# A change to a kernel

A Trainium2 kernel in Tile. Each change is traced through the code before it is run; then its result is given, and at the end why.

## The inputs

From the reference program:

~~~python
D_MODEL = 1024
BATCH = 1
SEQ = 512
DEPTH = 1
CHUNK = 64
D_MIX = D_MODEL
HEAD_DIM = 64
ATT_WIDTH = 3 * D_MIX // 8
ATT_HEADS = ATT_WIDTH // HEAD_DIM
ATT_PAST_CHUNKS = 8
ATT_BAND = (ATT_PAST_CHUNKS + 1) * CHUNK
REL_CLIP = 128
ML_WIDTH = 3 * D_MIX // 8
ML_HEADS = ML_WIDTH // HEAD_DIM
CONV_WIDTH = 4
GLA_WIDTH = D_MIX - ATT_WIDTH - ML_WIDTH
GLA_HEADS = 4
GLA_DV = GLA_WIDTH // GLA_HEADS
GLA_DK = GLA_DV // 2
GLA_KW = GLA_HEADS * GLA_DK
GLA_RANK = 16
GLA_TAU = 16.0
IN_SPLITS = (ATT_WIDTH, ATT_WIDTH, ATT_WIDTH, ATT_WIDTH,
             ML_WIDTH, ML_WIDTH, ML_WIDTH, ML_WIDTH, ML_HEADS, ML_HEADS, ML_WIDTH,
             GLA_KW, GLA_KW, GLA_WIDTH, GLA_RANK, GLA_WIDTH)
D_IN = sum(IN_SPLITS)
EPS = 1e-6
NEG = -1e30
MLA_HEADS = 8
QK_NOPE_DIM = 64
QK_ROPE_DIM = 32
QK_HEAD_DIM = QK_NOPE_DIM + QK_ROPE_DIM
V_HEAD_DIM = 64
Q_LORA_RANK = 256
KV_LORA_RANK = 128
ROPE_THETA = 10000.0
Q_BLOCK = 128
MLA_OUT = MLA_HEADS * V_HEAD_DIM
RWKV_HEADS = 8
def setup_inputs(seed=0):
    out = dict(first_inputs(seed))
    for name, value in second_inputs(seed + 1).items():
        if name != "x":
            out[name + "_2"] = value
    return out
def setup_inputs(seed=0):
    import zlib
    import numpy as np
    out = dict(_drawn_inputs(seed))
    spreads = {}
    factors = {'b_alpha': 2.772,
     'rel_bias': 7.004,
     'q_norm_g_2': 3.966,
     'kv_norm_g_2': 3.301,
     'mla_out_g_2': 4.472,
     'rwkv_w2_2': 8.0,
     'rwkv_a0_2': 4.002,
     'rwkv_a2_2': 4.034,
     'rwkv_k_k_2': 8.0,
     'rwkv_k_a_2': 5.991,
     'rwkv_gn_g_2': 6.605,
     'rwkv_gn_b_2': 7.302,
     'router_b_2': 3.964,
     'exp_b1_2': 8.0,
     'exp_b2_2': 6.427,
     'ln2_g_2': 2.809,
     'ln2_b_2': 2.863}
    for name, (base, spread) in spreads.items():
        noise = np.random.default_rng([zlib.crc32(name.encode()), seed]).standard_normal(out[name].shape)
        drawn = base * np.exp(spread * noise) if base else spread * noise
        out[name] = __import__('jax').numpy.asarray(drawn.astype(out[name].dtype))
    for name, factor in factors.items():
        out[name] = (out[name] * factor).astype(out[name].dtype)
    return out
~~~

## The kernel

This version passes the check below. Parts that the changes do not touch are left out, as marked.

~~~python
import numpy as np
from contextlib import ExitStack
from types import SimpleNamespace
import concourse.bass as bass
from concourse import mybir
F32 = mybir.dt.float32
F32R = mybir.dt.float32r
I32 = mybir.dt.int32
U32 = mybir.dt.uint32
U8 = mybir.dt.uint8
AF = mybir.ActivationFunctionType
OP = mybir.AluOpType
AX = mybir.AxisListType
PSUM = bass.MemoryType.PSUM
P = 128
S = 512
NT = S // P
NI = 2 * NT
D = 1024
KD = D // P
# ... lines 21 to 25 left out
TOPK = 4
# ... lines 27 to 29 left out
PLACES = [0] + [r for pair in zip(range(17, E), range(2, 17)) for r in pair]
# ... lines 31 to 51 left out
def constants():
# ... lines 53 to 56 left out
    pairs = lambda s: ((t // s % 2 == 0) & (u // s == t // s + 1)).astype(np.float32)
    half = lambda m, s, j: m.reshape(P, 64 // s, 2, s)[:, :, j].reshape(P, 64)
    gm = [half(pairs(s), s, 1) for s in LEVELS]
    gm.append(((t // LEVELS[-1] == u // LEVELS[-1]) & (t <= u)).astype(np.float32))
# ... lines 61 to 71 left out
    for n, sz in enumerate((16, 32)):
        xy[:, 2 * n + 1] = half(pairs(sz), sz, 1)
        xy[:, 2 * n] = half(pairs(sz).T, sz, 0)
    c["xymask"] = xy
    c["dblk"] = np.ascontiguousarray((t // 16 == np.arange(8)[None, :]).astype(np.float32))
    c["eye16"] = np.broadcast_to(np.eye(16, dtype=np.float32).reshape(1, 256), (P, 256)).copy()
# ... lines 78 to 80 left out
    hs = np.zeros((P, 2), np.float32)
    hs[:64, 0] = 1.0
    hs[64:, 1] = 1.0
    c["hsel"] = hs
    c["bd2"] = np.kron(np.eye(2), np.ones((64, 64))).astype(np.float32)
# ... lines 86 to 89 left out
    c["invf"] = np.broadcast_to((10000.0 ** (-np.arange(0, 32, 2, dtype=np.float64) / 32)).astype(np.float32), (P, 16)).copy()
    return c
class K:
    def __init__(self, tc, nc, I, ctx):
        self.tc, self.nc, self.I, self.ctx = tc, nc, I, ctx
        self.uid = 0
    def pool(self, name, bufs=1, space=None, ctx=None, side=None):
        kw = {} if space is None else {"space": space}
        if side is not None:
            kw["side"] = side
        if space is not bass.MemoryType.DRAM:
            kw["reuse_waits"] = "tile"
        return (ctx or self.ctx).enter_context(self.tc.tile_pool(name=name, bufs=bufs, **kw))
    def t(self, pool, shape, dt=F32, tag=None, bufs=None):
        self.uid += 1
        kw = {}
        if tag is not None:
            kw["tag"] = tag
        if bufs is not None:
            kw["bufs"] = bufs
        return pool.tile(list(shape), dt, name=f"{tag or 't'}_{self.uid}", **kw)
    def unit(self, src, nk, n, parts=None, after=(), gain=None):
        nc = self.nc
        assert nk * n <= self.usize
        raw = self.t(self.rawp, [P, self.usize], tag="raw")
        r = raw[:, :nk * n].rearrange("p (k n) -> p k n", k=nk)
        nc.sync.dma_start(r, src)
        if gain is not None:
            nc.gpsimd.tensor_mul(r, r, gain)
        if parts is None:
            parts = [self.t(p, [P, self.usize], F32R, tag=n_)[:, :nk * n].rearrange("p (k n) -> p k n", k=nk)
                     for p, n_ in ((self.hip, "hi"), (self.lop, "lo"))]
        hi, lo = parts
        with ExitStack() as order:
            for ins in after:
                order.enter_context(self.tc.issue_after(ins))
            nc.scalar.copy(hi, r)
# ... lines 127 to 133 left out
    def rsqrt(self, out, x, n, scale, eps):
        self.nc.vector.tensor_scalar(out=out, in0=x, scalar1=scale, scalar2=eps, op0=OP.mult, op1=OP.add)
        return self.nc.gpsimd.tensor_tensor(out=out, in0=out, in1=self.mhalf[:, :n], op=OP.pow)
    def stream(self, ctx, usize, raw, hi, lo, side="right"):
# ... lines 138 to 142 left out
def setup(k, ctx):
    nc, I = k.nc, k.I
# ... lines 145 to 156 left out
    k.ones = k.t(cp, [P, P], tag="ones")
    nc.vector.memset(k.ones, 1.0)
def transpose_split(k, psp, src, nk, hi, lo, scale=None, src_tag=None):
    nc = k.nc
    for kk in range(nk):
        ps = k.t(psp, [P, S], tag="ps")
        for t in range(NT):
            nc.tensor.transpose(ps[:, t * P:(t + 1) * P], src(t, kk), k.ident)
        evac_split(k, ps, hi[:, kk], lo[:, kk], None if scale is None else scale(kk))
def evac_split(k, ps, hi, lo, sc=None):
    nc = k.nc
    if sc is None:
        nc.scalar.copy(hi, ps)
        nc.vector.tensor_sub(lo, ps, hi)
    else:
        nc.scalar.activation(hi, ps, AF.Identity, scale=sc)
        nc.vector.scalar_tensor_tensor(out=lo, in0=ps, scalar=sc, in1=hi.bitcast(F32), op0=OP.mult, op1=OP.subtract)
def block1(k):
    nc, I, tc = k.nc, k.I, k.tc
    st = ExitStack()
    with st:
        mmp = k.pool("mm1", 4, PSUM, st)
        psp = k.pool("ps1", 3, PSUM, st)
        psb = k.pool("psb1", 1, PSUM, st)
        mctx = ExitStack()
        yp = k.pool("y1", 1, None, st)
        sm = k.pool("sm1", 2, None, st)
        y = k.t(yp, [P, NT, D], tag="y")
        w = I["w_in"].rearrange("(k p) n -> p k n", p=P)
        body = ExitStack()
        with body:
            hp = k.pool("hn1", 1, None, body)
# ... lines 189 to 202 stand in the diff
                transpose_split(k, psp, lambda t, kk: x[:, t, kk * P:(kk + 1) * P], KD, hh, hl,
                                lambda kk: k.pv[:, PV["norm_g"]][:, kk:kk + 1])
            rope_tables(k, psb)
            mod = Mod(k, k.pool("mod", 2, None, mctx, "right"), psb)
            def proj_T(c0, n, evac):
                run_all(proj_T_pieces(c0, n, evac))
            def proj_T_pieces(c0, n, evac):
                nf = n // P
                us = [k.unit(w[:, i * 4:(i + 1) * 4, c0:c0 + n], 4, n) for i in range(2)]
                pss = [k.t(mmp, [P, S], tag="mm") for _ in range(nf)]
                for i, (uh, ul) in enumerate(us):
                    for f in range(nf):
                        for j in range(4):
                            kk = i * 4 + j
                            fs = slice(f * P, (f + 1) * P)
                            k.mm3(pss[f], uh[:, j, fs], ul[:, j, fs], hh[:, kk], hl[:, kk], kk == 0, kk == KD - 1)
                            yield
                    mod.step()
                for f in range(nf):
                    evac(f, pss[f])
                    mod.step()
# ... lines 224 to 230 left out
            def proj_tok_pieces(c0, n, evac):
# ... lines 232 to 235 left out
                pss = [k.t(mmp, [P, S], tag="mm") for _ in range(NT)]
                for i, (uh, ul) in enumerate(us):
                    for t in range(NT):
                        for j in range(kc):
                            kk = i * kc + j
                            ts = slice(t * P, (t + 1) * P)
                            k.mm3(pss[t][:, :n], hh[:, kk, ts], hl[:, kk, ts], uh[:, j], ul[:, j], kk == 0, kk == KD - 1)
                        yield
                    mod.step()
                for t in range(NT):
                    evac(t, pss[t])
                    if parts == 2 and t % 2:
                        mod.step()
            ap = (k.pool("att", 1, None, body), k.pool("attw", 3, None, body))
            a = SimpleNamespace()
            with ExitStack() as c2:
                more = attention_inputs(k, a, proj_T_pieces, proj_tok_pieces, ap[0])
                gla(k, proj_T, proj_tok, psp, psb, y, c2, more)
                run_all(more)
            attention(k, a, psp, y, ap[1], mod.step)
            with ExitStack() as c2:
                ml = (k.pool("ml", 1, None, c2), k.pool("mlw", 2, None, c2))
                mlstm(k, proj_T, proj_tok, psp, psb, y, *ml, attention_gate(k, proj_tok_pieces, y, ap[1]), mod.step, early)
        mod.finish()
        mod_rows(k, mod.pool)
        mctx.close()
# ... lines 262 to 266 left out
        x = k.t(op, [P, NT, D], tag="xr")
# ... lines 268 to 271 left out
        ss = k.t(op, [P, NT, 2], tag="ss2")
# ... lines 273 to 287 left out
        def finish(ps, t, nh):
# ... lines 289 to 291 left out
            junk = k.t(ow, [P, S], tag="junk")
            nc.scalar.activation(junk, xt, AF.Square, accum_out=ss[:, t, nh:nh + 1])
            nc.vector.tensor_mul(xt, xt, fg[:, ns])
            nc.vector.bn_stats(stats[t][:, nh], xt)
            if nh:
                b2.rows(t, x[:, t], stats[t], ss[:, t], ow)
        unit = lambda i: k.unit(wo[:, i * 2:(i + 1) * 2, :S], 2, S)
        us = {i: unit(i) for i in order[:2]}
        pss = [k.t(mmp, [P, S], tag="mm") for _ in range(NT)]
        transposed(order[0])
        for n, i in enumerate(order):
            if n + 1 < len(order):
                transposed(order[n + 1])
            for t in range(NT):
                product(pss[t], t, i, us[i])
# ... lines 307 to 309 left out
        for t in range(NT):
            finish(pss[t], t, 0)
        pss = [k.t(mmp, [P, S], tag="mm") for _ in range(NT)]
        for t in range(NT):
            for i in order:
                product(pss[t], t, i, ur[i])
                if t > 1 and i == order[0]:
                    b2.inputs(t - 2, x[:, t - 2], ow, psp)
            finish(pss[t], t, 1)
# ... lines 319 to 321 left out
def silu2(k, pool, out, ps, n, tag):
    th = k.t(pool, [P, S], tag=tag)[:, :n]
    k.nc.scalar.activation(th, ps, AF.Tanh, scale=0.5)
    k.nc.vector.scalar_tensor_tensor(out=out, in0=th, scalar=1.0, in1=ps, op0=OP.add, op1=OP.mult)
def log_sigmoid(k, pool, out, x, n, rows, bias):
# ... lines 327 to 330 left out
    nc.scalar.activation(a, x, AF.Abs, bias=bias)
    nc.scalar.activation(a, a, AF.Exp, scale=-1.0)
    nc.scalar.activation(a, a, AF.Ln, bias=k.one[rows])
    nc.vector.tensor_scalar(out=m, in0=x, scalar1=bias, scalar2=0.0, op0=OP.add, op1=OP.min)
    nc.vector.tensor_sub(out, m, a)
def gla(k, proj_T, proj_tok, psp, psb, y, ctx, more):
    nc, I = k.nc, k.I
# ... lines 338 to 346 left out
    with k.tc.tile_pool(name="glam", bufs=1) as mp:
        raw = k.t(mp, [P, nm], tag="raw")
# ... lines 349 to 356 left out
    def ev_v(t, ps):
        nc.scalar.copy(v[:, t], ps[:, :256])
        nc.scalar.copy(ga[:, t], ps[:, 256:272])
# ... lines 360 to 382 left out
    def ev_qk(f, ps):
        if f == 0:
            nc.scalar.mul(q, ps, 32 ** -0.5)
        else:
            nc.scalar.copy(kt, ps)
# ... lines 388 to 394 left out
    def levels():
        for n, s in enumerate(LEVELS + (0,)):
            X = k.t(gw, [P, S], tag="X")
            if s:
# ... lines 399 to 403 left out
                nc.scalar.activation(X, X, AF.Exp)
                nc.vector.tensor_mul(Xv[:, :, 0], Xv[:, :, 0], kv[:, :, 0])
                nc.vector.tensor_mul(Xv[:, :, 1], Xv[:, :, 1], qv[:, :, 1])
                L = R = X
                second = lambda a: a.rearrange("p t (n h s) -> p t n h s", h=2, s=s)[:, :, :, 1]
                mask = masks[:, n * 64:n * 64 + 64].rearrange("p (n s) -> p n s", s=s).unsqueeze(1).to_broadcast([P, NT, 64 // s, s])
            else:
                vb = lambda a: a.rearrange("p (n s) -> p n s", s=sl)
                nc.vector.tensor_sub(vb(X), vb(bl), vb(bl)[:, :, sl // 2 - 1:sl // 2].to_broadcast([P, S // sl, sl]))
                L, R = (k.t(gw, [P, S], tag=t) for t in ("XL", "XR"))
                nc.scalar.activation(L, X, AF.Exp, scale=-1.0)
                nc.scalar.activation(R, X, AF.Exp)
                nc.vector.tensor_mul(L, L, kt)
# ... lines 417 to 419 left out
            pss = [k.t(psp if h < 3 else psb, [P, S], tag="ps") for h in range(4)]
            for i in range(NT):
                ts = slice(i * P, (i + 1) * P)
                for h, ps in enumerate(pss):
                    hs = slice(h * 32, (h + 1) * 32)
                    nc.tensor.matmul(ps[:, ts], L[hs, ts], R[hs, ts], start=True, stop=True)
            for h, ps in enumerate(pss):
                nc.vector.copy_predicated(second(att[:, h]), mask, second(ps.rearrange("p (t n) -> p t n", t=NT)))
                yield
    together([levels()], more, FILL)
    bend = b.rearrange("p (n s) -> p n s", n=NT)[:, :, P - 1:P]
    eq = k.t(gp, [P, S], tag="eq")
    nc.scalar.activation(eq, b, AF.Exp)
# ... lines 433 to 437 left out
    nc.scalar.activation(ek, ek, AF.Exp)
# ... lines 439 to 443 left out
    nc.scalar.copy(ekt, pk[:, :3 * P])
    o = k.t(gp, [P, NT, 256], tag="o")
    state = None
    for t in range(NT):
        ts = slice(t * P, (t + 1) * P)
        po = k.t(psp, [P, S], tag="ps")
        if state is not None:
            nc.tensor.matmul(po[:, :256], eq[:, ts], state, start=True, stop=False)
        for h in range(4):
            nc.tensor.matmul(po[:, h * 64:(h + 1) * 64], att[:, h, t], v[:, t, h * 64:(h + 1) * 64],
                             start=state is None, stop=state is None or h == 3)
        nc.scalar.copy(o[:, t], po[:, :256])
        if t < NT - 1:
# ... lines 457 to 460 left out
            if state is not None:
# ... lines 462 to 464 left out
def head_norm(k, pool, num, rden, G, out, nh, gain=None):
    nc = k.nc
    nv = num if len(num.shape) == 4 else num.rearrange("p t (h d) -> p t h d", h=nh)
    ss = k.t(pool, [P, NT, nh], tag="hn_ss", bufs=1)
    sf = ss.rearrange("p t h -> p (t h)")
    for t in range(NT):
        sq = k.t(pool, [P, nh, 64], tag="hn_sq")
        nc.scalar.activation(sq, nv[:, t], AF.Square)
        nc.vector.tensor_reduce(out=ss[:, t], in_=sq, axis=AX.X, op=OP.add)
    if rden is not None:
# ... lines 475 to 477 left out
    if rden is not None:
        nc.vector.tensor_mul(sf, sf, rden)
    def apply():
        for t in range(NT):
            sq = k.t(pool, [P, nh, 64], tag="hn_sq")
            nc.vector.tensor_mul(sq, nv[:, t], ss[:, t].unsqueeze(2).to_broadcast([P, nh, 64]))
            h3 = lambda a: a.rearrange("p (h d) -> p h d", h=nh)
            if gain is None:
# ... lines 486 to 490 left out
def mlstm(k, proj_T, proj_tok, psp, psb, y, mp, mw, more, step, early):
    nc, I = k.nc, k.I
    gctx = ExitStack()
# ... lines 494 to 501 left out
    nsel = k.t(mp, [38, 6, P], F32R, tag="nsel")
    nc.vector.scalar_tensor_tensor(
        out=nsel, in0=k.ident[0:38, 0:6].unsqueeze(2).to_broadcast([38, 6, P]), scalar=-1.0,
        in1=k.ident[0:38, 32:38].unsqueeze(2).to_broadcast([38, 6, P]), op0=OP.mult, op1=OP.subtract)
    def ev_o(t, ps):
        nc.scalar.copy(gate[:, t, 0:6], ps[:, 384:390])
        nc.scalar.copy(gate[:, t, 32:38], ps[:, 390:396])
        nc.scalar.activation(A[:, t], ps[:, :384], AF.Tanh, scale=0.5)
    proj_tok(2688, 396, ev_o)
    pg = k.t(psb, [P, S], tag="ps")
# ... lines 512 to 515 left out
    zero = k.t(mw, [P, S], tag="Dt")[0:6]
# ... lines 517 to 521 left out
    M = k.t(tp, [P, S], tag="ls_a")[0:38]
# ... lines 523 to 526 left out
    Mr = k.t(mp, [38, S], F32R, tag="M")
    nc.vector.tensor_copy(Mr, M)
    nc.vector.tensor_sub(Mr[32:38], M[0:6], Mr[0:6])
    pu = k.t(psb, [P, S], tag="ps")
    for t in range(NT):
        nc.tensor.transpose(pu[:, t * 38:(t + 1) * 38], um[:, t * P:(t + 1) * P], k.ident[:38, :38])
    uT = k.t(mp, [P, NT, 38], tag="uT")
    nc.vector.tensor_copy(uT, pu[:, :NT * 38].rearrange("p (t n) -> p t n", t=NT))
    em = k.t(mp, [P, NT, 6], tag="em")
    nc.scalar.activation(em, uT[:, :, 32:38], AF.Exp, scale=-1.0)
    gctx.close()
    cw = k.t(mp, [P, 24], tag="cw")
    nc.vector.tensor_scalar_mul(cw, k.pv[:, PV["conv"]], 0.5)
    qk = k.t(mp, [P, 6, S], tag="qk")
    def conv(f0):
        def ev(f, ps):
            f = f0 + f
            c = k.t(mw, [P, S], tag="cv")
            th = k.t(mw, [P, S], tag="Dt")
            nc.scalar.activation(c, ps, AF.Identity, scale=cw[:, f * 4 + 3:f * 4 + 4])
            for j in (2, 1, 0):
                d = 3 - j
                nc.vector.scalar_tensor_tensor(out=c[:, d:], in0=ps[:, :S - d], scalar=cw[:, f * 4 + j:f * 4 + j + 1],
                                               in1=c[:, d:], op0=OP.mult, op1=OP.add)
            nc.scalar.activation(th, c, AF.Tanh)
            nc.vector.scalar_tensor_tensor(out=qk[:, f], in0=th, scalar=1.0, in1=c, op0=OP.add, op1=OP.mult)
        return ev
    for i in range(3):
        proj_T(1536 + 256 * i, 256, conv(2 * i))
    def ev_v(t, ps):
# ... lines 557 to 588 stand in the diff
    nc.vector.tensor_max(rden, rden, em)
    nc.vector.reciprocal(rden, rden)
    nc.vector.tensor_scalar_mul(gg, gg, 0.25)
    norm = head_norm(k, mw, num[:, :, :, 0:64], rden.rearrange("p t h -> p (t h)"), A, A, 6, gg)
    early(3084, 384)
    norm()
    def ev_g(t, ps):
        B = k.t(mw, [P, S], tag="cv")[:, :384]
        silu2(k, mw, B, ps[:, :384], 384, "Dt")
        nc.vector.tensor_mul(A[:, t], A[:, t], B)
    proj_tok(3084, 384, ev_g)
def attention_inputs(k, a, proj_T_pieces, proj_tok_pieces, ap):
    nc, I = k.nc, k.I
    qk = a.qk = k.t(ap, [P, 6, S], tag="qk")
    v = a.v = k.t(ap, [P, NT, 384], tag="v")
    bias = a.bias = k.t(ap, [P, 6, S], tag="bias")
    nc.scalar.dma_start(bias, I["relx"])
    for h in range(6):
        nc.gpsimd.memset(bias[0:64, h, S - 64:], NEG)
    def ev(f0):
        def e(f, ps):
            if f0 + f < 3:
                nc.scalar.mul(qk[:, f0 + f], ps, 0.125)
            else:
                nc.scalar.copy(qk[:, f0 + f], ps)
        return e
    for i in range(3):
        yield from proj_T_pieces(256 * i, 256, ev(2 * i))
    def ev_v(t, ps):
        nc.scalar.copy(v[:, t], ps[:, :384])
    yield from proj_tok_pieces(768, 384, ev_v)
# ... lines 620 to 635 stand in the diff
            nc.vector.reciprocal(st.sums, st.sums)
            nc.vector.tensor_mul(y[:, i, 0:384].rearrange("p (h d) -> p h d", h=6),
                                 st.po[:, :384].rearrange("p (h d) -> p h d", h=6),
                                 st.sums.unsqueeze(2).to_broadcast([P, 6, 64]))
    for i in range(NT):
        st = SimpleNamespace()
        for h in range(6):
            run_all(head(i, h, st))
def attention_gate(k, proj_tok_pieces, y, aw):
    nc = k.nc
    def ev_g(t, ps):
        g = k.t(aw, [P, S], tag="s")[:, :384]
        silu2(k, aw, g, ps[:, :384], 384, "pT")
# ... lines 649 to 659 stand in the diff
                                   op0=OP.add, op1=OP.max, accum_out=mx)
    nc.vector.tensor_scalar_mul(mx, mx, -scale)
    nc.scalar.activation(s[:, :L], s[:, :L], AF.Exp, bias=mx, scale=scale, accum_out=total)
    yield
    pt = k.t(psp, [P, S], tag="ps")
    for j in range(i + 1):
        nc.tensor.transpose(pt[:, j * P:(j + 1) * P], s[:, j * P:(j + 1) * P], k.ident)
    pT = k.t(pool, [P, S], tag="pT")
    nc.any.tensor_copy(pT[:, :L], pt[:, :L])
    yield
    out = out()
    for j in range(i + 1):
        nc.tensor.matmul(out, pT[:, j * P:(j + 1) * P], v(j), start=j == 0, stop=j == i)
def staggered(gens):
    cur = None
    for g in gens:
        next(g)
        yield
        if cur is not None:
            yield from cur
        cur = g
    yield from cur
def together(gens, fill=None, rate=0.0):
    gens = list(gens)
    due = 0.0
    while gens:
        n = len(gens)
        for g in list(gens):
            if next(g, gens) is gens:
                gens.remove(g)
            due += rate / n
            while due >= 1.0:
                next(fill, None)
                due -= 1.0
def run_all(gen):
    for _ in gen:
        pass
def summed(k, ps, group):
    for i, (o, a, b) in enumerate(group):
        k.nc.tensor.matmul(ps[:, o], a, b, start=i == 0, stop=i == len(group) - 1)
def bcast(k, pool, name, tag, n=None, off=0, bufs=None, eng=None):
    sl = RV[name]
    n = n or sl.stop - sl.start
    t = k.t(pool, [P, n], tag=tag, bufs=bufs)
    (eng or k.nc.scalar).dma_start(t, k.I["rv"][0:1, sl.start + off:sl.start + off + n].to_broadcast([P, n]))
    return t
# ... lines 706 to 711 stand in the diff
C3 = float(2 * np.pi - 6.28125 - np.float64(np.float32(2 * np.pi - 6.28125)))
MAGIC = 12582912.0
def rope_tables(k, psp):
    nc, I = k.nc, k.I
    k.cosn = k.t(k.cp, [P, NT, 16], tag="cosn")
    k.sinn = k.t(k.cp, [P, NT, 16], tag="sinn")
    k.cst = k.t(k.cp, [P, S], tag="cst")
    with ExitStack() as st:
        p = k.pool("rope", 1, None, st)
        pi = k.t(p, [P, NT], I32, tag="pi")
        nc.scalar.dma_start(pi, I["pos"])
        invf = k.t(p, [P, 16], tag="invf")
        nc.scalar.dma_start(invf, I["invf"])
        pf = k.t(p, [P, NT], tag="pf")
# ... lines 726 to 738 left out
        nc.scalar.activation(k.cosn, n, AF.Sin, scale=-1.0, bias=half)
# ... lines 740 to 743 left out
        ps = k.t(psp, [P, S], tag="ps")
# ... lines 745 to 747 left out
class Mod:
    def __init__(self, k, pool, psp):
        self.k, self.pool, self.psp = k, pool, psp
# ... lines 751 to 753 left out
        nc.scalar.activation(self.act, c, AF.Tanh, scale=0.5)
# ... lines 755 to 759 left out
        self.raw = []
        self.wait = 13
    def load(self):
# ... lines 763 to 767 left out
        self.raw.append(k.t(self.pool, [P, D], tag="mraw"))
        k.nc.sync.dma_start(self.raw[-1], k.I["ada_w"][kk * P:(kk + 1) * P, v * D:(v + 1) * D])
    def step(self):
        self.wait -= 1
        if self.wait > 0:
            return
        if self.wait == 0:
            for _ in range(2):
                self.load()
        elif self.todo:
            self.piece(*self.todo.pop(0))
            self.load()
    def finish(self):
        while self.todo:
            self.step()
    def piece(self, v, kk):
        k = self.k
        nc = k.nc
        raw = self.raw.pop(0)
        if kk == 0:
            self.acc = k.t(self.pool, [P, D], tag="acc", bufs=1)
# ... lines 789 to 794 left out
        ps = k.t(self.psp, [P, S], tag="ps")
        for j in range(KD):
            nc.tensor.matmul(ps[:, j:j + 1], self.acc[:, j * P:(j + 1) * P], k.ones[:, 0:1], start=True, stop=True)
# ... lines 798 to 801 left out
        if v == 5:
# ... lines 803 to 810 left out
            rows = k.t(self.pool, [P, D], tag="mraw")[:32, :P]
            nc.vector.tensor_copy(rows, ps[:32, :P])
            nc.sync.dma_start(k.modd.rearrange("v (k p) -> (v k) p", p=P), rows)
MR = {n: i for i, n in enumerate(("gt1", "sh2", "sc2", "gt2", "ln1_g", "ln1_b", "emb_g", "emb_b"))}
def mod_rows(k, pool):
    nc = k.nc
    raw = k.t(pool, [P, D], tag="mraw")
# ... lines 818 to 821 left out
    nc.sync.dma_start(b, k.I["rv"][0, RV["ada_b"].start + 2 * D:RV["ada_b"].stop].rearrange("(v p c) -> p v c", p=P, v=4))
# ... lines 823 to 833 left out
def mod_row(k, pool, name, tag, lo=0, n=D, bufs=None, eng=None):
# ... lines 835 to 840 left out
    st = k.t(pool, [P, 2, 6], tag="ln_st")
# ... lines 842 to 851 left out
class Block2:
    def __init__(self, k):
        self.k = k
        self.hctx = ExitStack()
        hp = k.pool("h2", 1, None, self.hctx, "right")
        self.hh = k.t(hp, [P, KD, S], F32R, tag="hh")
        self.hl = k.t(hp, [P, KD, S], F32R, tag="hl")
        dp = k.pool("xd", 1, bass.MemoryType.DRAM)
        self.xd = k.t(dp, [S, D], tag="xd")
        self.base = k.t(dp, [S, D], tag="base")
        self.yd = k.t(dp, [S + P, D], tag="yd")
    def rows(self, t, x, stats, ss, pool):
# ... lines 864 to 868 left out
        nc.vector.tensor_add(e[:, 0:1], ss[:, 0:1], ss[:, 1:2])
        nc.vector.tensor_scalar(out=e[:, 0:1], in0=e[:, 0:1], scalar1=LN_EPS / D, scalar2=LN_EPS * EPS, op0=OP.mult, op1=OP.add)
# ... lines 871 to 873 left out
        nc.scalar.activation(x, x, AF.Identity, scale=mv[:, 1:2], bias=e[:, 1:2])
        nc.sync.dma_start(self.xd[t * P:(t + 1) * P], x)
    def inputs(self, t, x, pool, psp):
# ... lines 877 to 885 left out
        for i in range(2):
# ... lines 887 to 892 left out
            if i:
                for j in range(4):
                    kk = i * 4 + j
                    nc.scalar.activation(h[:, j], p3[:, j], AF.Identity, scale=self.sc[:, kk:kk + 1], bias=self.sh[:, kk:kk + 1])
# ... lines 897 to 900 left out
            nc.scalar.copy(self.hh[:, ks, ts], h)
            nc.vector.tensor_sub(self.hl[:, ks, ts], h, self.hh[:, ks, ts])
    def run(self, stream, ctx, tail):
# ... lines 904 to 906 left out
        with ExitStack() as st:
            self.rwkv_setup(st)
            lat = self.lp = k.pool("mlat", 1, None, st)
            with ExitStack() as s0:
# ... lines 911 to 916 left out
                for f in range(4):
                    together([self.quarter(f), self.projections(f + 1) if f < 3 else self.mla_lat(lat)] + sub)
                    sub = [self.substitute(self.q[f - 1:f + 1])] if f % 2 else []
                next(*sub)
            self.hctx.close()
            stream.close()
            tail.setup(ctx)
            with ExitStack() as s1:
                left = st.pop_all()
                k.stream(s1, S, 2, 2, 2)
                self.po = k.pool("po", 1, PSUM, s1)
# ... lines 928 to 934 left out
                with ExitStack() as s2:
                    self.mp = k.pool("rwi", 4, None, s2)
                    together([self.invert(0), self.invert(1)] + sub, mla, RATES[0])
                    together([self.invert(2), self.invert(3)], mla, RATES[1])
                with ExitStack() as s2:
                    self.mp = k.pool("rwm", 4, None, s2)
                    together([self.chain(f) for f in range(4)], mla, RATES[2])
                    run_all(mla)
                left.close()
# ... lines 944 to 947 left out
    def residual(self, ctx):
        k = self.k
        nc = k.nc
        p = k.pool("base", 1, None, ctx)
        for nh in range(2):
            ns = slice(nh * S, (nh + 1) * S)
            eg, eb = (mod_row(k, p, n, n, nh * S, S) for n in ("emb_g", "emb_b"))
            for t in range(NT):
# ... lines 956 to 960 left out
                nc.sync.dma_start(self.base[ts, ns], x)
# ... lines 962 to 970 left out
    def proj_T(self, *c0):
# ... lines 972 to 974 left out
        pss = [k.t(self.mmp, [P, S], tag="mm") for _ in c0]
        for s in (slice(0, S // 2), slice(S // 2, S)):
            for ps, (uh, ul) in zip(pss, us):
                for kk in range(KD):
                    k.mm3(ps[:, s], uh[:, kk], ul[:, kk], self.hh[:, kk, s], self.hl[:, kk, s], kk == 0, kk == KD - 1)
        return pss
    def projections(self, f, pk=None):
# ... lines 982 to 984 left out
        for n, (c, i) in enumerate(((512, 4), (0, 0), (1024, 8))):
            ps = pk
            if n or pk is None:
# ... lines 988 to 990 left out
                for kk in range(KD):
                    k.mm3(ps, uh[:, kk], ul[:, kk], self.hh[:, kk], self.hl[:, kk], kk == 0, kk == KD - 1)
# ... lines 993 to 997 left out
    def rwkv_setup(self, ctx):
        k = self.k
        nc, I = k.nc, k.I
# ... lines 1001 to 1016 left out
        for f in range(4):
# ... lines 1018 to 1025 left out
            self.q.append(q)
        for f, q in enumerate(self.q):
            q.mb = k.t(rp, [P, NI, P], tag=f"mb{f}")
    def quarter(self, f):
        k = self.k
        q = self.q[f]
        yield from self.feature(f, q.km, q.rm)
        yield from self.removal(q)
    def mixed(self, f, ps, out):
        k = self.k
        k.nc.scalar.activation(out, ps, AF.Identity, scale=self.c["om"][:, f:f + 1])
        k.nc.vector.scalar_tensor_tensor(out=out[:, 1:], in0=ps[:, :S - 1], scalar=k.pv[:, PV["mu"]][:, f:f + 1],
                                         in1=out[:, 1:], op0=OP.mult, op1=OP.add)
    def lora(self):
# ... lines 1040 to 1060 left out
        nc.scalar.activation(self.gd, self.gd, AF.Tanh, scale=0.5)
        nc.vector.tensor_scalar(out=self.gd, in0=self.gd, scalar1=0.5, scalar2=0.5, op0=OP.mult, op1=OP.add)
        return pk
    def feature(self, f, km, rm):
# ... lines 1065 to 1072 left out
        nc.scalar.activation(sq, km, AF.Square, scale=k.pv[:, PV["k_k"]][:, f:f + 1])
# ... lines 1074 to 1076 left out
        k.nc.scalar.copy(q.vt, v3(pt))
# ... lines 1078 to 1080 left out
        for s in range(2):
            ss = slice(s * 256, s * 256 + 256)
            nc.tensor.matmul(pw[:, ss], c["wa2"][0:64, fs], self.wa[0:64, ss], start=True, stop=True)
            nc.tensor.matmul(pa[:, ss], c["wa2"][64:128, fs], self.wa[64:128, ss], start=True, stop=True)
        th = T("th")
        nc.scalar.activation(th, pw, AF.Tanh, scale=0.5, bias=c["half"][:, f:f + 1])
        ta = T("ta")
        nc.scalar.activation(ta, pa, AF.Tanh, scale=0.5, bias=c["half"][:, 4 + f:5 + f])
        yield
        pss = self.head_sums(sq)
        rn = k.t(rt, [P, 8], tag="rn")
        nc.vector.tensor_scalar_max(rn, pss[:, :8], 1e-24)
# ... lines 1093 to 1095 left out
        for t in range(NT):
            nc.vector.tensor_tensor_scan(out=cs[:, t, 1:], data0=th[:, t * P:(t + 1) * P], data1=k.ones, initial=0.0,
                                         op0=OP.add, op1=OP.add)
        pd = k.t(rt, [P, NT, P + 1], tag="pd")
        nc.scalar.activation(pd, cs, AF.Exp, scale=-CC, bias=c["shift"][:, 0:1])
# ... lines 1101 to 1106 left out
        nc.scalar.activation(ip, cs[:, :, 1:], AF.Exp, scale=CC, bias=c["shift"][:, 1:2])
        nc.scalar.activation(q.pc, cs[:, :, P], AF.Exp, scale=-CC)
# ... lines 1109 to 1113 left out
        nc.scalar.copy(h8(rh), rb)
# ... lines 1115 to 1119 left out
        for t in range(NT):
            for r in (rh, rl):
                nc.tensor.matmul(prb[:, t * P:(t + 1) * P], r[:, t * P:(t + 1) * P], k.identr, start=r is rh, stop=r is rl)
# ... lines 1123 to 1136 left out
        ps = k.t(self.psp, [P, S], tag="ps")
# ... lines 1138 to 1140 left out
    def removal(self, q):
        k = self.k
        nc, c = k.nc, self.c
        pss = [k.t(self.psp, [P, S], tag="ps") for _ in range(2)]
        for t in range(NT):
            ts = slice(t * P, (t + 1) * P)
            for a, ps in enumerate(pss):
                hs = slice(a * 64, (a + 1) * 64)
                nc.tensor.matmul(ps[:, ts], q.be[hs, ts], q.ar[hs, 0, ts], start=True, stop=True)
        for a, ps in enumerate(pss):
# ... lines 1151 to 1153 left out
        for i in range(0, NI, 4):
            X = k.t(self.rt, [P, 4, P], tag="X", bufs=1)
# ... lines 1156 to 1159 left out
    def substitute(self, qs):
# ... lines 1161 to 1164 left out
        tb = k.t(self.lp, [P, 256], tag="junk").rearrange("p (a b) -> p a b", a=16)
# ... lines 1166 to 1169 left out
        for n, q in enumerate(qs):
            nc.sync.dma_start(d1[n].rearrange("i p t -> p i t"), q.cb)
        nc.sync.dma_start(ab, flat(d1))
        for _ in range(3):
# ... lines 1174 to 1180 left out
        for n, q in enumerate(qs):
            nc.sync.dma_start(q.cb, d2[n].rearrange("i p t -> p i t"))
    def invert(self, f):
# ... lines 1184 to 1190 left out
        X = k.t(mp, [P, NI, P], tag="X")
# ... lines 1192 to 1195 left out
        for i4 in range(0, NI, 4):
# ... lines 1197 to 1199 left out
            nc.scalar.copy(X[:, i4:i4 + 4], ps.rearrange("p (a n) -> p a n", a=4))
            yield
        for s in (16, 32):
# ... lines 1203 to 1206 left out
            for i4 in range(0, NI, 4):
# ... lines 1208 to 1212 left out
                nc.scalar.copy(U, v4(pu))
# ... lines 1214 to 1223 left out
        lo, hi = slice(0, 64), slice(64, 128)
# ... lines 1225 to 1228 left out
        nc.scalar.copy(U[hi], pu[hi].rearrange("p (a n) -> p a n", a=NI))
        yield
        py = ps_of()
        for i in range(NI):
            nc.tensor.matmul(py[lo, i * 64:(i + 1) * 64], U[hi, i], Y[hi, i, hi], start=True, stop=True)
        nc.scalar.copy(Y[lo, :, hi], py[lo].rearrange("p (a n) -> p a n", a=NI))
        self.q[f].Y = Y
    def chain(self, f):
# ... lines 1237 to 1250 left out
        for t in range(NT):
            mo = k.t(mp, [P, 2, 3, P], tag="mo")
            pss = [ps_of() for _ in range(2)]
            for a, ps in enumerate(pss):
                nc.tensor.matmul(ps[:, :P], q.be[HS[a], T(t)], q.ar[HS[a], 1, T(t)], start=True, stop=True)
            for a, ps in enumerate(pss):
                nc.tensor.matmul(ps[:, P:3 * P], q.ka[HS[a], T(t)], q.ar[HS[a], :, T(t)], start=True, stop=True)
            for a, ps in enumerate(pss):
# ... lines 1259 to 1261 left out
            if t < NT - 1:
                kt = k.t(mp, [P, 2, P], tag="kt")
                ps = ps_of()
                for a, src in enumerate((q.be, q.ka)):
                    nc.tensor.transpose(ps[:, T(a)], src[:, T(t)], k.ident)
                nc.scalar.copy(kt, ps[:, :2 * P].rearrange("p (a n) -> p a n", a=2))
# ... lines 1268 to 1270 left out
            if state is not None:
                group.append((slice(0, P), q.ar[:, 0, T(t)], state))
            summed(k, pr, group)
            R = k.t(self.rp, [P, P], tag=f"cb{f}")
            nc.scalar.copy(R, pr[:, :P])
# ... lines 1276 to 1283 left out
            if t < NT - 1:
# ... lines 1285 to 1289 left out
                if state is not None:
# ... lines 1291 to 1293 left out
            po = ps_of()
            group = [(hw(a), mo[:, a, 2], q.vt[:, t, hw(a)]) for a in range(2)]
            if state is not None:
                group.append((slice(0, P), q.ar[:, 1, T(t)], state))
            summed(k, po, group + [(hw(a), mo[:, a, 0], SA[:, hw(a)]) for a in range(2)])
            nc.scalar.copy(o[:, t], po[:, :P])
# ... lines 1300 to 1339 left out
        for h, hs in enumerate(H):
            nc.scalar.activation(sq, o[:, hs], AF.Square, bias=mean[:, h:h + 1], accum_out=var[:, h:h + 1])
        k.rsqrt(var, var, 2, 1.0 / 64, GN_EPS)
        for h, hs in enumerate(H):
            nc.vector.scalar_tensor_tensor(out=o[:, hs], in0=o[:, hs], scalar=mean[:, h:h + 1], in1=A[:, hs], op0=OP.add, op1=OP.mult)
        for h, hs in enumerate(H):
            nc.vector.scalar_tensor_tensor(out=o[:, hs], in0=o[:, hs], scalar=var[:, h:h + 1], in1=B[:, hs], op0=OP.mult, op1=OP.add)
    def mla_lat(self, lp):
        k = self.k
        nc, I = k.nc, k.I
        lat = self.lat = k.t(lp, [P, NT, 416], tag="lat")
        ss = k.t(lp, [P, NT, 2], tag="ss")
        w = I["w_in_2"].rearrange("(k p) n -> p k n", p=P)
        for ch in range(2):
            cs = slice(ch * 208, (ch + 1) * 208)
            us = [k.unit(w[:, i * 4:(i + 1) * 4, cs], 4, 208) for i in range(2)]
            pss = [k.t(self.mmp, [P, S], tag="mm") for _ in range(2)]
# ... lines 1357 to 1367 left out
        for t in range(NT):
            for j, (a, b) in enumerate(((0, 256), (256, 384))):
                junk = k.t(lp, [P, 256], tag="junk")
# ... lines 1371 to 1377 left out
    def mla_proj(self, ctx):
        k = self.k
        nc, I = k.nc, k.I
# ... lines 1381 to 1383 left out
        aw = self.aw = k.pool("mlaw", 2, None, self.actx, "right")
# ... lines 1385 to 1401 left out
        ps = k.t(self.psp, [P, S], tag="ps")
# ... lines 1403 to 1413 left out
    def mla_heads(self, g):
        k = self.k
        nc, I = k.nc, k.I
        qh, ql = self.qh, self.ql
        qT = k.t(self.cp, [P, 2, S], tag="qT")
        kT = k.t(self.cp, [P, 2, S], tag="kT", bufs=1)
        uh, ul = k.unit(I["w_kv"][0:1, :, g * P:(g + 1) * P].rearrange("a p n -> p a n"), 1, P)
        ps = k.t(self.psp, [P, S], tag="ps")
# ... lines 1422 to 1434 left out
    def mla_attend(self):
        k = self.k
        nc = k.nc
        aw = self.aw
        h3 = lambda a, n: a.rearrange("p (h d) -> p h d", h=n)
        ss = k.t(self.aw, [P, NT, 4], tag="ssm", bufs=1)
        def head(g, i, h, st):
            if i + h == 0:
                st.qT, st.kT = self.mla_heads(g)
            if h == 0:
                st.sums[i] = k.t(aw, [P, 2], tag="sums")
            sums = st.sums[i]
            hh = 2 * g + h
            def out():
                if h == 0:
                    st.po = k.t(self.po, [P, P], tag="po")
                return st.po[:, h * 64:(h + 1) * 64]
            yield from softmax_pv(k, aw, self.psp, st.qT[:, h, i * P:(i + 1) * P], st.kT[:, h], self.tri,
                                  lambda j: self.v[:, j, hh * 64:(hh + 1) * 64], out, sums[:, h:h + 1], i,
                                  float(96 ** -0.5))
            if h == 0:
                return
            nc.vector.reciprocal(sums, sums)
            o = self.mixm[:, i, g * P:(g + 1) * P]
            nc.vector.tensor_mul(h3(o, 2), h3(st.po, 2), sums.unsqueeze(2).to_broadcast([P, 2, 64]))
            junk = k.t(aw, [P, P], tag="junk")
            nc.scalar.activation(junk, o, AF.Square, accum_out=ss[:, i, g:g + 1])
            if g < 3:
                return
            rs = k.t(aw, [P, 1], tag="ss1")
            nc.vector.tensor_reduce(out=rs, in_=ss[:, i], axis=AX.X, op=OP.add)
            k.rsqrt(rs, rs, 1, 1.0 / S, EPS)
            o = self.mixm[:, i]
            nc.vector.scalar_tensor_tensor(out=o, in0=o, scalar=rs, in1=self.mg, op0=OP.mult, op1=OP.mult)
        sts = [SimpleNamespace(sums=[None] * NT) for _ in range(4)]
        yield from staggered([head(g, i, h, sts[g]) for g in range(4) for i in range(NT) for h in range(2)])
# ... lines 1471 to 1474 left out
        hi = k.t(ap, [P, 3, S], F32R, tag="qh")
# ... lines 1476 to 1512 left out
        hi = k.t(ap, [P, 3, S], F32R, tag="qh")
# ... lines 1514 to 1522 left out
class Tail:
# ... lines 1524 to 1604 left out
        nc, I, p = k.nc, k.I, self.mp
        self.rw = k.t(p, [P, KD, E], tag="rws")
        ps = k.t(psp, [P, S], tag="ps")
# ... lines 1608 to 1634 left out
        nc.scalar.activation(x, x, AF.Identity, scale=mv[:, 1:2], bias=mv[:, 2:3])
        nc.scalar.dma_start(self.hd[t * P:(t + 1) * P], x)
    def route(self, t, rt, pool):
# ... lines 1638 to 1643 left out
        L = k.t(pool, [P, E], tag="L")
# ... lines 1645 to 1656 left out
        pp = k.t(self.psp, [P, S], tag="ps")
# ... lines 1658 to 1697 left out
        r.before = k.t(pool, [P, NT, E], tag="before")
# ... lines 1699 to 1702 left out
        r.slot = k.t(pool, [P, 2], tag="slot")
# ... lines 1704 to 1714 left out
        r.pm = k.t(pool, [P, NT, E], tag="pm")
# ... lines 1716 to 1721 left out
    def slots(self, pool, es, ps=None):
# ... lines 1723 to 1742 left out
        ps = k.t(self.psp, [P, S], tag="ps")
# ... lines 1744 to 1750 left out
    def places_of(self, pool):
# ... lines 1752 to 1762 left out
        more = k.t(pool, [E, E], tag="more")
# ... lines 1764 to 1772 left out
        po = k.t(self.psp, [P, S], tag="ps")
# ... lines 1774 to 1783 left out
        pp = k.t(self.psp, [P, S], tag="ps")
# ... lines 1785 to 1796 left out
        held = k.t(pool, [E, 1], tag="own")
        nc.vector.tensor_mul(tmp, self.takes[W], self.places[W, 1])
        nc.vector.tensor_reduce(out=held, in_=tmp, axis=AX.X, op=OP.add)
        ps = k.t(self.psp, [P, S], tag="ps")
        nc.tensor.matmul(ps[:, W], held.to_broadcast([E, P]), k.ident[W, W], start=True, stop=True)
        self.held = k.t(pool, [P, E], tag="held")
# ... lines 1803 to 1809 left out
    def make_lists(self, pool):
# ... lines 1811 to 1817 left out
        pairs = k.t(pool, [P, NT, TOPK, 2], I32, tag="pairs")
# ... lines 1819 to 1842 left out
        nc, I, tc = k.nc, k.I, k.tc
        self.prev = None
        self.mw = mw = k.pool("moew", 2, None, ctx, "right")
# ... lines 1846 to 1859 left out
        before = None
# ... lines 1861 to 1911 left out
    def more(self, e, blk):
# ... lines 1913 to 1915 left out
        slots = k.t(self.mw, [P, 2], I32, tag="slots")
# ... lines 1917 to 1927 left out
        st = SimpleNamespace(nb=4, rows=rows[:, 0], gate=gate[:, 0], two=two)
# ... lines 1929 to 1954 left out
    def up(self, st, x, takes, units, then):
        k = self.k
        nc, tc = k.nc, k.tc
        mw = self.mw
        mm = nc.tensor.matmul
        ps = [k.t(self.hp, [P, S], tag="h") for _ in range(st.nb)]
        with ExitStack() as order:
            if self.prev is not None:
                order.enter_context(tc.issue_after(self.prev))
            for i in range(KD):
# ... lines 1965 to 1971 left out
                if i == KD - 2:
# ... lines 1973 to 1975 left out
                    bias = k.t(mw, [P, S], tag="bias")
                    nc.scalar.copy(bias, pb)
        self.prev = last.ins
        st.u = [self.swiglu(ps[b], bias) for b in range(st.nb)]
        st.uT = None
    def swiglu(self, ps, bias):
        k = self.k
        nc = k.nc
        mw = self.mw
# ... lines 1985 to 1993 left out
        nc.scalar.activation(th, g, AF.Tanh, scale=0.5 * SWIGLU)
# ... lines 1995 to 1997 left out
    def turn_u(self, st):
        k = self.k
        st.uT = []
        for b0 in range(0, st.nb, 2):
# ... lines 2002 to 2005 left out
            uT = k.t(self.mw, [P, 4, P], tag="uT")
# ... lines 2007 to 2012 left out
        ps = [k.t(self.yp, [P, S], tag="y") for _ in range((st.nb + 1) // 2)]
        of = lambda b: ps[b // 2][:, b % 2 * 256:(b % 2 + 1) * 256]
# ... lines 2015 to 2051 left out
        ps = k.t(self.psp, [P, S], tag="ps")
# ... lines 2053 to 2062 left out
    def final(self, out):
# ... lines 2064 to 2071 left out
        def total(t):
# ... lines 2073 to 2091 left out
        t.psp = k.pool("ps3", 2, PSUM, ctx)
# ... lines 2093 to 2166 left out
    I = {n[3:]: nc.dram_tensor(n, a.shape, mybir.dt.from_np(a.dtype), kind="ExternalInput").ap() for n, a in arrays.items()}
# ... lines 2168 to 2172 left out
~~~

## The check

Each version is built for the chip and then run in the instruction-level simulator with its race detector on. The run must end, and the outputs must be finite and agree with the reference within bounds. A version can fail by a data race, a semaphore race, a deadlock, NaN or inf, wrong values, a read of memory that it has not written, or a refusal by the build. The simulator fills memory that was never written with NaN and refuses most reads of bytes that still belong to an earlier tile. Tile gives a tile its slot at its first write; tiles of one tag take their slots in the order in which the code first writes them, while other ready work may be reordered; a deadlock over slots is found when the kernel is built.

## Change 1, to the kernel above

~~~diff
--- before.py
+++ after.py
@@ -189,14 +189,21 @@
             hh = k.t(hp, [P, KD, S], F32R, tag="hh")
             hl = k.t(hp, [P, KD, S], F32R, tag="hl")
             with k.tc.tile_pool(name="x1", bufs=1) as xp:
-                junk = k.t(xp, [P, D], tag="junk")
+                junk = [k.t(xp, [P, D], tag=f"junk{i}") for i in range(2)]
                 x = k.t(xp, [P, NT, D], tag="x")
                 for t in range(NT):
                     nc.sync.dma_start(x[:, t], I["x"][t * P:(t + 1) * P])
                 ss = k.t(xp, [P, NT], tag="ss")
                 rs = k.t(xp, [P, NT], tag="rs")
+                warm = k.t(psb, [P, S], tag="ps")
+                for _ in range(WARM):
+                    nc.tensor.matmul(warm[:, :P], k.ones, k.ones, start=True, stop=True)
                 for t in range(NT):
-                    nc.scalar.activation(junk, x[:, t], AF.Square, accum_out=ss[:, t:t + 1])
+                    if t % 2:
+                        nc.vector.scalar_tensor_tensor(out=junk[1], in0=x[:, t], scalar=1.0, in1=x[:, t], op0=OP.mult, op1=OP.mult,
+                                                       accum_out=ss[:, t:t + 1])
+                    else:
+                        nc.scalar.activation(junk[0], x[:, t], AF.Square, accum_out=ss[:, t:t + 1])
                     k.rsqrt(rs[:, t:t + 1], ss[:, t:t + 1], 1, 1.0 / D, EPS)
                     nc.vector.tensor_scalar_mul(x[:, t], x[:, t], rs[:, t:t + 1])
                 pre = {3724: [k.unit(w[:, i * 2:(i + 1) * 2, 3724:3996], 2, 272) for i in range(3)]}
@@ -557,32 +564,43 @@
         nc.scalar.copy(v[:, t, :, 0:64], ps[:, :384].rearrange("p (h d) -> p h d", h=6))
     proj_tok(2304, 384, ev_v)
     num = k.t(mp, [P, NT, 6, 65], tag="num")
-    def head(h):
-        hs = slice((h % 2) * 64, (h % 2) * 64 + 64)
-        pm = k.t(psp, [P, S], tag="ps")
-        nc.tensor.matmul(pm, nsel[:, h], Mr, start=True, stop=True)
-        sd = []
+    pctx = ExitStack()
+    pp = k.pool("mlp", 1, None, pctx)
+    def pair(m):
+        hh = (2 * m, 2 * m + 1)
+        pm = []
+        for h in hh:
+            pm.append(k.t(psp, [P, S], tag="ps"))
+            nc.tensor.matmul(pm[-1], nsel[:, h], Mr, start=True, stop=True)
+        sd = [[], []]
         for j in range(NT):
             n = S - j * P
-            Dt = k.t(mw, [P, S], tag="Dt")
-            nc.scalar.activation(Dt[:, :n], pm[:, j * P:], AF.Exp, bias=uT[:, j, h:h + 1])
-            nc.gpsimd.affine_select(out=Dt[:, :P], in_=Dt[:, :P], pattern=[[1, P]], compare_op=OP.is_ge, fill=0.0,
-                                    base=0, channel_multiplier=-1)
-            ps = k.t(psp, [P, S], tag="ps")
-            nc.tensor.matmul(ps[:, :n], qk[hs, 3 + h // 2, j * P:(j + 1) * P], qk[hs, h // 2, j * P:], start=True, stop=True)
-            s = k.t(mw, [P, n], tag=f"sd{j}")
-            nc.vector.scalar_tensor_tensor(out=s[:, :n], in0=ps[:, :n], scalar=0.125, in1=Dt[:, :n], op0=OP.mult, op1=OP.mult)
-            sd.append(s)
-        yield
-        po = k.t(psp, [P, S], tag="ps")
-        for i in range(NT):
-            for j in range(i + 1):
-                nc.tensor.matmul(po[:, i * 65:(i + 1) * 65], sd[j][:, (i - j) * P:(i - j + 1) * P], v[:, j, h],
-                                 start=j == 0, stop=j == i)
-        nc.scalar.copy(num[:, :, h], po[:, :NT * 65].rearrange("p (t d) -> p t d", t=NT))
-        step()
-        yield
-    together([staggered([head(h) for h in range(6)])], more, MORE)
+            Dt = [k.t(pp, [P, S], tag="Dp", bufs=4) for _ in hh]
+            for a, h in enumerate(hh):
+                nc.scalar.activation(Dt[a][:, :n], pm[a][:, j * P:], AF.Exp, bias=uT[:, j, h:h + 1])
+                nc.gpsimd.affine_select(out=Dt[a][:, :P], in_=Dt[a][:, :P], pattern=[[1, P]], compare_op=OP.is_ge, fill=0.0,
+                                        base=0, channel_multiplier=-1)
+            pss = [k.t(p_, [P, S], tag="ps") for p_ in (psp, psb)]
+            for a, ps in enumerate(pss):
+                hs = slice(a * 64, a * 64 + 64)
+                nc.tensor.matmul(ps[:, :n], qk[hs, 3 + m, j * P:(j + 1) * P], qk[hs, m, j * P:], start=True, stop=True)
+            for a, ps in enumerate(pss):
+                s = k.t(pp, [P, n], tag=f"sd{j}", bufs=2)
+                nc.vector.scalar_tensor_tensor(out=s[:, :n], in0=ps[:, :n], scalar=0.125, in1=Dt[a][:, :n], op0=OP.mult, op1=OP.mult)
+                sd[a].append(s)
+            if j % 2:
+                yield
+        for a, h in enumerate(hh):
+            po = k.t(psp, [P, S], tag="ps")
+            for i in range(NT):
+                for j in range(i + 1):
+                    nc.tensor.matmul(po[:, i * 65:(i + 1) * 65], sd[a][j][:, (i - j) * P:(i - j + 1) * P], v[:, j, h],
+                                     start=j == 0, stop=j == i)
+            nc.scalar.copy(num[:, :, h], po[:, :NT * 65].rearrange("p (t d) -> p t d", t=NT))
+            step()
+            yield
+    together([staggered([pair(m) for m in range(3)])], more, MORE)
+    pctx.close()
     run_all(more)
     rden = k.t(mp, [P, NT, 6], tag="rden")
     nc.vector.scalar_tensor_tensor(out=rden, in0=num[:, :, :, 64], scalar=-1.0, in1=num[:, :, :, 64], op0=OP.mult, op1=OP.max)
@@ -620,16 +638,23 @@
 def attention(k, a, psp, y, aw, step):
     nc = k.nc
     qk, v, bias = a.qk, a.v, a.bias
+    def scores(i, m):
+        pss = [k.t(psp, [P, S], tag="ps") for _ in range(2)]
+        for a, ps in enumerate(pss):
+            hs = slice(a * 64, a * 64 + 64)
+            nc.tensor.matmul(ps[:, :(i + 1) * P], qk[hs, m, i * P:(i + 1) * P], qk[hs, 3 + m, :(i + 1) * P], start=True, stop=True)
+        return pss
     def head(i, h, st):
-        hs = slice((h % 2) * 64, (h % 2) * 64 + 64)
         if h == 0:
             st.sums = k.t(aw, [P, 6], tag="sums")
         def out():
             if h == 0:
                 st.po = k.t(psp, [P, S], tag="ps")
             return st.po[:, h * 64:(h + 1) * 64]
-        yield from softmax_pv(k, aw, psp, qk[hs, h // 2, i * P:(i + 1) * P], qk[hs, 3 + h // 2], bias[:, h],
-                              lambda j: v[:, j, h * 64:(h + 1) * 64], out, st.sums[:, h:h + 1], i, 1.0)
+        if h % 2 == 0:
+            st.ps = scores(i, h // 2)
+        yield from softmax_pv(k, aw, psp, None, None, bias[:, h], lambda j: v[:, j, h * 64:(h + 1) * 64], out,
+                              st.sums[:, h:h + 1], i, 1.0, st.ps[h % 2])
         if h % 2:
             step()
         if h == 5:
@@ -649,11 +674,12 @@
         o = y[:, t, 0:384]
         nc.vector.scalar_tensor_tensor(out=o, in0=o, scalar=0.5, in1=g, op0=OP.mult, op1=OP.mult)
     return proj_tok_pieces(1152, 384, ev_g)
-def softmax_pv(k, pool, psp, qT, kT, bias, v, out, total, i, scale):
+def softmax_pv(k, pool, psp, qT, kT, bias, v, out, total, i, scale, ps=None):
     nc = k.nc
     L = (i + 1) * P
-    ps = k.t(psp, [P, S], tag="ps")
-    nc.tensor.matmul(ps[:, :L], qT, kT[:, :L], start=True, stop=True)
+    if ps is None:
+        ps = k.t(psp, [P, S], tag="ps")
+        nc.tensor.matmul(ps[:, :L], qT, kT[:, :L], start=True, stop=True)
     s = k.t(pool, [P, S], tag="s")
     mx = k.t(pool, [P, 1], tag="mx")
     nc.vector.tensor_tensor_reduce(out=s[:, :L], in0=ps[:, :L], in1=bias[:, S - L:], scale=1.0, scalar=-3.0e38,
@@ -706,6 +732,7 @@
 I1, I2 = 2, 3
 LB = (4, 5, 6, 7, 12, 13, 14, 15)
 FILL = 1.0
+WARM = 56
 MORE = 1.0
 RATES = (1.8, 1.8, 2.7)
 C1, C2 = 6.28125, float(np.float32(2 * np.pi - 6.28125))
~~~

### Trace

1. The hunks, in order.
- Hunk 1 (`block1`): `junk` becomes two [P, D] tiles with tags `junk0` and `junk1`. A `warm` tile takes `psb` tag "ps" and gets 56 matmuls of `k.ones` by `k.ones`. Odd t computes its sum of squares with a vector `scalar_tensor_tensor` and `accum_out`.
- Hunk 2 (`mlstm`): `head(h)` becomes `pair(m)`, with a new pool `mlp`: tag `Dp` with 4 slots and tags `sd0` to `sd3` with 2 slots each. PSUM comes from `psp` (3 slots) and `psb` (1 slot). There are now yields after j = 1 and j = 3, of which the one after j = 1 is new.
- Hunk 3 (`attention`): `scores(i, m)` writes two `psp` tiles per pair of heads, and `head` hands one of them to `softmax_pv`.
- Hunk 4 (`softmax_pv`): an optional `ps` argument.
- Hunk 5: the constant `WARM = 56`.

2. Hunk 1, warm matmuls. Who writes `k.ones` before the first read? `nc.vector.memset(k.ones, 1.0)` in `setup` does, under that name and for all [P, P]. The output is 128 fp32 columns, 512 bytes of one 2 KiB bank, each with `start=True`, so the product is finite and is never read. The next `psb` tile belongs to `rope_tables`. `warm` has no reader, so its release depends only on its own matmuls. This closes.

3. Hunk 1, the squares. For t = 1 and 3, `out=junk[1]`, `in0=x[:, t]`, `scalar=1.0`, `in1=x[:, t]`, with `op0` and `op1` both multiply, give x·1·x per element. The intended `accum_out` is their sum in `ss[:, t:t + 1]`. Both inputs are the same SBUF bytes, starting in the same quadrant, so the Trainium skill's Vector engine hang condition (two SBUF inputs that start in different quadrants) is not met. For t = 0 and 2 the ScalarE form remains, into `junk[0]`. `k.rsqrt` reads `ss` under the same name. Growth is 4 KiB per partition in a short-lived pool, and the whole total cannot be formed from the printed lines. Nothing fails here on the printed evidence.

4. Hunks 3 and 4, `attention`. Does the pair of score tiles exhaust `psp`? The driver is `run_all(head(i, h, st))`, so heads run one after another.
- i = 0, h = 0: `scores` writes s0 and s1 (slots 0 and 1). `softmax_pv` reads s0 in `tensor_tensor_reduce`; `pt` takes slot 2; `st.po` takes slot 0 after s0 is released.
- h = 1: s1 is read, and `pt` reuses slot 2 once the copy to `pT` is done.
- h = 2: s2 and s3 need two slots beside `st.po`. Slots 1 and 2 come free through work already written earlier. `pt` then takes the slot of s2, whose only reader is the reduce before it.
- h = 4 and 5 repeat this, and after h = 5 `st.po` is read by the multiply into `y` and released. i = 1 to 3 have the same tile sequence with L = 256 to 512.
Every wait points back in the code's order. This closes.

5. Are the operands in `scores` the right ones? For a = 0, `hs` = 0:64 and h = 2m; for a = 1, `hs` = 64:128 and h = 2m + 1. These equal the removed `(h % 2) * 64` and `h // 2`. The two matmuls use different row groups and go to separate PSUM tiles, hence separate banks, as the Trainium skill's PSUM page requires of row tiles. The local `a` in `scores` shadows the parameter, but `qk`, `v` and `bias` were already taken from it. The `mla_attend` call passes no `ps`, so it goes through `if ps is None`. No fault here.

6. Hunk 2, values within one pair. `pm[a]` holds `nsel[:, h]` by `Mr` for h = 2m + a. `Dt[a]` is exp of it with bias `uT[:, j, h:h + 1]`, masked in its first 128 columns. `sd[a][j]` has width 512, 384, 256, 128 for j = 0 to 3. The slice `(i - j) * P` to `(i - j + 1) * P` at i = 3, j = 0 is 384:512, inside the width. Arithmetic and indices agree with the removed code.

7. Hunk 2, the order across pairs. `staggered` does `next(g)`, then `yield`, then `yield from cur`. The old `head` first yielded after all four j. The new `pair` first yields at `if j % 2: yield` with j = 1. By hand:
- `next(pair 0)`: `pm` tiles A0 and A1, then j = 0 and 1, then a yield.
- `next(pair 1)`: `pm` tiles B0 and B1, then j = 0 and 1, then a yield.
- Only then `yield from` pair 0: j = 2 and 3, then the two `po` tiles.
So pair 1's first half is written between the halves of pair 0.

8. Does `psp` have room for that? Its pool is `k.pool("ps1", 3, PSUM, st)`. A0 and A1 are still to be read by `pm[a][:, j * P:]` for j = 2 and 3, so they keep two slots. The third served pair 0's `ps` for j = 0 and 1 and is free once the j = 1 `s` is made. B0 takes it. B1 now needs A0 or A1 to be released.

9. Could A0 be released by letting pair 0's later exponentials run ahead, since they are ready apart from their output slot? They write `Dt` tiles of tag `Dp`. In the code's order that tag is written by pair 0 j = 0, 1 (4 tiles), then pair 1 j = 0, 1 (4 tiles), then pair 0 j = 2, 3. Tiles of one tag are first written in that order. Pair 1's second `Dp` tile is written by the activation that reads `pm[1]`, which is B1. The circle is: B1 waits for the release of A0 or A1; that release waits for the j = 2 and 3 exponentials of pair 0; their `Dp` tiles wait behind pair 1's `Dt[1]`; that tile waits for B1. No engine order breaks it.

10. Would one more PSUM slot hide the problem? Tag `sd0` has `bufs=2`, and pair 0 fills both slots. Pair 1's first `s` of `sd0` needs pair 0's `po` matmuls, the readers of `sd[a][0]`. Those also need pair 0's `sd2` and `sd3`, made from `ps` tiles in `psb`, whose single slot must first serve pair 1's j = 0 tile, and that tile's reader is the blocked `s`. This is a second circle through `sd0` and `psb`, independent of the first.

11. Can `more` or `step()` free anything? The filler is `proj_tok_pieces`, which uses `mmp` tag "mm" and the stream units, while `step` takes `psb` tiles. Neither releases A0, A1 or `sd0`, so the circles stand.

12. Remaining places. `pctx.close()` comes after all three pairs have run, so no pair uses `mlp` afterwards. `mlp` needs 4 × 2048 + 2 × (2048 + 1536 + 1024 + 512) = 18432 bytes, while `mw` drops its `sd` tiles of 10240 bytes: a growth of 8192 bytes. The total cannot be formed with the pools left out, so a space refusal stays possible but unsupported.

13. Weighing. The attention, warm-up and square changes close. The certain fault is the slot cycle in `mlstm`, at the first entry into pair 1: B1 in `psp` against pair 0's unread `pm` tiles, held in place by the order of `Dp`, with the `sd0` cycle behind it. It follows from the first-write order on every schedule. The forecast is a deadlock over slots, found when the kernel is built.

Verdict before the run: it deadlocks (chance of passing: 3 in 100).

### Result

The version deadlocked.

~~~text
DeadlockException: Deadlock detected!
Tile ps_498_2450 (needed by I-2451, InstMatmult from kernel.py::574) is waiting for a slot of tag 'ps' of pool 'ps1' (bufs=3); all of that tag's slots are held by ps_467_2382, ps_468_2384, ps_497_2448.
Tile ps_508_2473 (needed by I-2475, InstMatmult from kernel.py::586) is waiting for a slot of tag 'ps' of pool 'psb1' (bufs=1); all of that tag's slots are held by ps_502_2459.
Tile cv_608_2973 (needed by I-2976, InstTensorScalarPtr from kernel.py::332) is waiting for a slot of tag 'cv' of pool 'mlw' (bufs=2); all of that tag's slots are held by cv_604_2963, cv_606_2968.
Tile hi_649_3151 (needed by I-3153, InstTensorCopy from kernel.py::126) is waiting for a slot of tag 'hi' of pool 'hi10' (bufs=3); all of that tag's slots are held by hi_630_3039, hi_633_3045, hi_644_3107.
Tile raw_655_3225 (needed by I-3226, InstDMACopy from kernel.py::116) is waiting for a slot of tag 'raw' of pool 'raw10' (bufs=3); all of that tag's slots are held by raw_648_3149, raw_653_3217, raw_654_3221.
If the tiles on a line above must be live at the same time, raise bufs= for their tag or give some of them another tag.
  line 2196, in kernel: with tile.TileContext(nc) as tc:
~~~

## Trying a fix

Steps 7 to 9 found it: line 574 is pair 1's `pm` matmul, `ps_498` is B1, `ps_467` and `ps_468` are A0 and A1, and `ps_497` is B0. The repair must finish each pair before the next, which also removes step 10's `sd0` circle.

~~~diff
--- before.py
+++ after.py
@@ -600,5 +600,5 @@
             step()
             yield
-    together([staggered([pair(m) for m in range(3)])], more, MORE)
+    together([(None for m in range(3) for _ in pair(m))], more, MORE)
     pctx.close()
     run_all(more)
~~~

Pair 0 writes both `po` tiles before pair 1 asks for `pm`, so waits on `psp`, `psb`, `Dp` and the two `sd` slots point back in code order. Pool sizes stay unchanged, leaving the 8192 bytes of growth from the change. The filler now gets three fewer turns, and `run_all(more)` finishes it. Remaining risks are a space refusal and the vector `accum_out`, neither reached by a completed run yet. Chance of passing: 87 in 100.

The patched version passed the check.

The pass confirms that running the pairs in turn cures the deadlock; on a chip the patched version was not run. "must finish each pair before the next" is false: one yield after all four j, with four slots per `sd` tag, also closes by this order, though it was not run and nothing printed shows that its 10240 more bytes per partition fit. "three fewer turns" is false too: both drivers yield 12 times. Given up is the code-order overlap of pairs. No hunk was tested alone.

## Why change 1 failed

The deciding rule is the check's stated slot rule: tiles of one tag are first written in the order in which the code writes them. So the exponentials that would free a `pm` slot cannot pass the next pair's `Dp` tiles. What protected the old `head` from this circle of `pm` slots was its single `pm` and a first yield that came after all four j, when that `pm` had no reader left.

On a chip. The build stops while the instructions are being ordered, so no program exists and nothing reaches a chip.

The trace in hindsight. Steps 7 to 9 decided it: the early yield, the three slots of `psp`, then the `Dp` order. The message confirms step 8 tile for tile.

Step 10 is false in "made from `ps` tiles in `psb`": only a = 1 uses `psb`, since `for p_ in (psp, psb)` gives a = 0 a `psp` tile. For a = 0 the circle closes through the four `Dp` slots, held by pair 1's j = 0 and 1. A second circle therefore does exist by this count, though it was not run alone; the patched version lacks it, because its pairs do not overlap.

The sums in step 12 recount correctly: 18432 bytes against 10240, growth 8192. The pass settles the doubts on space, squares, warm-up and attention together, in the check.

To carry over. When a generator driven by a staggering helper gets an earlier yield or holds more tiles, list the tiles still unread at that yield, add the next generator's first writes in code order, and compare with each tag's slots.
